# A change to a kernel

A Trainium2 kernel in raw Bass. Each change is traced through the code before it is run; then its result is given, and at the end why.

## The inputs

From the reference program:

~~~python
D_MODEL = 1024
BATCH = 1
SEQ = 1024
DEPTH = 2
DEC_BATCH = 1
DEC_SEQ = 256
PAST_LEN = 128
N_EVEN = (DEPTH + 1) // 2
N_ODD = DEPTH // 2
RW_HEADS = 8
RW_HEAD_DIM = 64
RW_WIDTH = RW_HEADS * RW_HEAD_DIM
RW_DECAY_RANK = 64
RW_ICLR_RANK = 64
RW_GATE_RANK = 128
RW_COLS = 3 * RW_WIDTH + 2 * RW_DECAY_RANK + 2 * RW_ICLR_RANK + RW_GATE_RANK
RW_GN_EPS = 64e-5
GD_HEADS = 4
GD_HEAD_DIM = 128
GD_WIDTH = GD_HEADS * GD_HEAD_DIM
GD_CONV = 5
GD_CHUNK = 64
GD_NORM_EPS = 1e-6
GD_COLS = 4 * GD_WIDTH + 4 * GD_HEADS
AB_COLS = RW_COLS + GD_COLS
AB_OUT = RW_WIDTH + GD_WIDTH
AT_Q_HEADS = 16
AT_KV_HEADS = 4
AT_GROUP = AT_Q_HEADS // AT_KV_HEADS
AT_HEAD_DIM = 64
AT_WINDOW = 128
AT_BLOCK = 128
AT_COLS = (AT_Q_HEADS + 2 * AT_KV_HEADS) * AT_HEAD_DIM
ROPE_DIM = AT_HEAD_DIM // 4
ROPE_THETA = 500000.0
N_EXPERTS = 32
N_GROUPS = 8
EXPERTS_PER_GROUP = N_EXPERTS // N_GROUPS
GROUP_SCORE_TOP = 2
TOP_K = 2
MOE_FF = 256
MOE_BLOCK = 128
ALPHA = (2 * DEPTH) ** 0.25
~~~

The reference program's inputs, by name, type and shape:

~~~text
x_prompt: float32 [1, 1024, 1024]
x_sample: float32 [1, 256, 1024]
c_prompt: float32 [1, 1024]
c_sample: float32 [1, 1024]
ada_w: float32 [2, 2, 1024, 3072]
ada_b: float32 [2, 2, 3072]
ln_g: float32 [2, 2, 1024]
ln_b: float32 [2, 2, 1024]
ab_w_in: float32 [1, 1024, 3984]
rw_mu: float32 [1, 1920]
rw_w0: float32 [1, 2, 512]
rw_w_up: float32 [1, 2, 64, 512]
rw_a0: float32 [1, 2, 512]
rw_a_up: float32 [1, 2, 64, 512]
rw_g_up: float32 [1, 128, 512]
rw_k_k: float32 [1, 512]
rw_k_a: float32 [1, 512]
rw_r_k: float32 [1, 8, 64]
rw_gn_g: float32 [1, 512]
rw_gn_b: float32 [1, 512]
gd_conv: float32 [1, 5, 1536]
gd_A_log: float32 [1, 2, 4]
gd_dt_bias: float32 [1, 2, 4]
gd_norm_g: float32 [1, 128]
ab_w_out: float32 [1, 1024, 1024]
at_w_in: float32 [1, 1024, 1536]
at_sink: float32 [1, 16]
at_w_out: float32 [1, 1024, 1024]
router_w: float32 [1024, 32]
router_bias: float32 [32]
moe_w_gate: float32 [2, 32, 1024, 256]
moe_w_up: float32 [2, 32, 1024, 256]
moe_w_down: float32 [2, 32, 256, 1024]
~~~

## The kernel

This version passes the check below. Parts that the changes do not touch are left out, as marked.

~~~python
import math
from contextlib import ExitStack
import concourse.bass as bass
import numpy as np
from concourse import mybir
F32 = mybir.dt.float32
I32 = mybir.dt.int32
U32 = mybir.dt.uint32
ALU = mybir.AluOpType
ACT = mybir.ActivationFunctionType
AX = mybir.AxisListType
ds = bass.ds
P = 128
D = 1024
KC = D // P
S_PROMPT, S_SAMPLE = 1024, 256
T = S_PROMPT + S_SAMPLE
TILES = T // P
TP = S_PROMPT // P
# ... lines 20 to 29 left out
AT_H, AT_KV, AT_N = 16, 4, 64
# ... lines 31 to 33 left out
E, GROUPS, PER = 32, 8, 4
# ... lines 35 to 40 left out
for _name, _w in [("ones", P), ("before", P), ("rank", 64), ("lane", P), ("steps", BLOCKS + 1), ("ident", P), ("diag2", P), ("half", 1), ("bias", 7),
# ... lines 42 to 44 left out
    CONST[_name] = slice(_at, _at + _w)
# ... lines 46 to 49 left out
def constant_tables():
# ... lines 51 to 60 left out
    c[:, CONST["bias"].start + 6] = -0.25 * DECAY * P
    c[:, CONST["unit"]] = (np.arange(32)[None, None, :] == 4 * np.arange(8)[None, :, None] + (s % 4)[:, :, None]).reshape(P, -1)
    c[:, CONST["eye4"]] = np.eye(4).reshape(1, -1)
    for d in range(2):
# ... lines 65 to 67 left out
        for n, step in enumerate((-0.5 * DECAY * (incl - 0.5).sum(0), -0.5 * DECAY * (strict - 0.5).sum(0),
                                  0.5 * DECAY * (incl - 0.5).sum(0))):
            c[:, CONST["bias"].start + 3 * d + n] = step
# ... lines 71 to 89 left out
        band[n, :, P:2 * P] = 0
        if n < 2:
            band[n, :, 2 * P:] = np.where(k <= q, 0, NEG)
    which = [0] + [1] * (TP - 2) + [2] + [0] + [1] * (TILES - TP - 2) + [2]
    tokens = np.concatenate([np.arange(last * P - 1, first * P - 1, -1) for first, last in SEQ_TILES]).reshape(TILES, P).T
    back = np.stack([tokens * CHUNKS * P // GD_W + (RWC * P // GD_W + n) for n in range(3)] + [T + tokens], 1).astype(np.int32)
    return {"const_f": c, "const_rope": rope, "const_back": np.ascontiguousarray(back),
            "const_tok": (np.arange(P)[:, None] + P * np.arange(TILES)[None, :]).astype(np.float32),
            "const_band": band[which]}
class Phase:
    def __init__(self, nc, name):
        self.nc, self.name, self.sems, self.ctx = nc, name, [], ExitStack()
    def sb(self, name, shape, dt=F32):
        return self.ctx.enter_context(self.nc.sbuf_tensor(f"{self.name}__{name}", shape, dt))
    def banks(self, n=8):
        return [self.ctx.enter_context(self.nc.psum_tensor(f"{self.name}__bank{b}", [P, 512], F32)) for b in range(n)]
    def sem(self, name):
        s = self.nc.alloc_semaphore(f"{self.name}__{name}")
        self.sems.append(s)
        return s
    def __enter__(self):
        return self
    def __exit__(self, *exc):
        if exc[0] is None:
            nums = sorted(s.num for s in self.sems)
            assert nums == list(range(nums[0], nums[-1] + 1))
            self.nc.clear_and_free_semaphores(range(nums[0], nums[-1] + 1))
            self.nc.all_engine_barrier()
        self.ctx.close()
        return False
class Chain:
    def __init__(self, eng, sem, per=0, base=0):
        self.eng, self.sem, self.per, self.base, self.n, self.i = eng, sem, per, base, 0, 0
    def turn(self, i):
        self.i, self.n = i, 0
    def end(self):
        assert self.n == self.per, f"{self.sem.name}: {self.n} links a turn, not {self.per}"
    def __call__(self, ins):
        self.n += 1
        ins.then_inc(self.sem, 1)
# ... lines 130 to 206 stand in the diff
PAD = 2
SAMPLE0 = PAD + S_PROMPT + 2 * PAD
ZW = SAMPLE0 + S_SAMPLE + PAD
SPAN = ZW - 2 * PAD
def column_of(c):
    if c < RWC:
        return c * P
    if c < LOW0:
        return (c + 3) * P
    return (c - 16) * P if c < AB0 else AB0 * P
def input_projection(nc, a):
    x_dram, mod, zt, zf = a["x_in"], a["mod"], a["zt"], a["zf"]
    w_dram = a["ab_w_in"][0].rearrange("(k p) n -> p k n", p=P)
    GR = ((0, 512), (512, 512), (1024, 256))
    with Phase(nc, "inp") as ph:
        ident = ph.sb("ident", [P, P])
        hT = ph.sb("hT", [P, KC, T])
        x = ph.sb("x", [P, 2, D])
        scol = ph.sb("scol", [P, 2, 2, KC])
        w = ph.sb("w", [P, 2, KC, P])
        z = ph.sb("z", [P, 2, ZW])
        cb = ph.sb("cb", [P, 2, T])
        tb = ph.sb("tb", [P, 2, TILES, P])
        mu = ph.sb("mu", [P, 15])
        half_mu = ph.sb("half_mu", [P, 15])
        keep = ph.sb("keep", [P, 15])
        taps = ph.sb("taps", [P, 5, 12])
        acc = ph.sb("acc", [P, 2, ZW])
        sqs = ph.sb("sqs", [P, TILES, P])
        rn = ph.sb("rn", [P, TILES])
        power = ph.sb("power", [P, TILES])
        bank = ph.banks(8)
        zbank = ((bank[0], bank[1], bank[2]), (bank[3], bank[4], bank[5]))
        tbank = (bank[6], bank[7], bank[6])
        cst, xt, ht, prep, vec = (ph.sem(n) for n in ("cst", "x_turned", "hT_ready", "prep", "vec"))
        x_loaded = (ph.sem("x_loaded0"), ph.sem("x_loaded1"))
        w_loaded = (ph.sem("w_loaded0"), ph.sem("w_loaded1"))
        stored = (ph.sem("stored0"), ph.sem("stored1"))
        z_mm, z_ev, cb_ready, conv, tr_mm, t_ev, nvec = (
            ph.sem(n) for n in ("z_mm", "z_ev", "cb_ready", "conv", "tr_mm", "t_ev", "vec_norm"))
# ... lines 247 to 251 left out
        with nc.Block() as block:
            @block.sync
            def _(sp):
                sp.dma_start(ident[:], a["const_f"][:, CONST["ident"]]).then_inc(cst, 16)
                for q in range(2):
                    for part in range(2):
                        sp.dma_start(scol[:, q, part], mod[0, q, part * D:(part + 1) * D].rearrange("(k p) -> p k", p=P),
# ... lines 259 to 264 left out
                with sp.Fori(0, TILES // 2) as p:
                    for j in range(2):
                        at = sp.snap(2 * p + (j + 1))
                        row = sp.snap((2 * p + j) * P)
                        sp.wait_ge(xt, at)
                        sp.dma_start(x[:, j], x_dram[ds(row, P), :]).then_inc(x_loaded[j], 16)
                sp.sem_inc(stored[0], 16)
                sp.sem_inc(stored[1], 16)
                def store(c, j):
                    at, col = (3 * c + 6, c * P) if isinstance(c, int) else (sp.snap(3 * c + 6), sp.snap(c * P))
                    sp.wait_ge(t_ev, at)
                    sp.dma_start(zt[:, ds(col, P)].rearrange("(t p) f -> p t f", p=P), tb[:, j]).then_inc(stored[j], 16)
                with sp.Fori(0, CONV0 // 2) as p:
# ... lines 278 to 282 left out
                with sp.Fori(CONV0 // 2 + 4, LOW0 // 2) as p:
# ... lines 284 to 290 left out
                for j in range(2):
                    sp.wait_ge(stored[j], 16 * (CHUNKS // 2 + 1))
# ... lines 293 to 295 left out
            def _(pe):
                pe.wait_ge(cst, 16 * 11)
                pe.sem_inc(xt, 2)
                with pe.Fori(0, TILES // 2) as p:
# ... lines 300 to 309 left out
                def project(c, j, pair):
                    pe.wait_ge(w_loaded[j], 16 * pair + 16)
# ... lines 312 to 329 left out
                with pe.Fori(0, CHUNKS // 2 - 1) as p:
# ... lines 331 to 338 left out
            def _(act):
# ... lines 340 to 348 left out
                def turned(c, j, pair):
                    act.wait_ge(stored[j], 16 * pair + 16)
# ... lines 351 to 366 left out
                with act.Fori(0, RWC // 2) as p:
# ... lines 368 to 370 left out
                with act.Fori(CONV0 // 2, GATE0 // 2) as p:
# ... lines 372 to 375 left out
                with act.Fori(GATE0 // 2, LOW0 // 2) as p:
# ... lines 377 to 392 left out
            def _(dve):
# ... lines 394 to 397 left out
                link = Chain(dve, vec, 3)
# ... lines 399 to 403 left out
                for q, (first, last) in enumerate(SEQ_TILES):
                    with dve.Fori(first // 2, last // 2) as p:
                        for j in range(2):
                            dve.wait_ge(xt, 2 * p + (j + 3))
                            at = dve.snap((2 * p + j) * P)
                            for k in range(KC):
                                ins = nc.vector.tensor_scalar(hT[:, k, ds(at, P)],
# ... lines 411 to 415 left out
                def shift(c, j, m, step, signal, last, n_last):
# ... lines 417 to 419 left out
                    nc.vector.tensor_tensor(acc[:, 0, 0:SPAN], z[:, j, PAD - 1:PAD - 1 + SPAN],
                                            z[:, j, PAD + 1:PAD + 1 + SPAN], ALU.add).then_inc(vec, 1)
                    dve.wait_ge(vec, step + 1)
                    nc.vector.tensor_scalar(acc[:, 1, 0:SPAN], z[:, j, PAD:PAD + SPAN], keep[:, m], None,
                                            ALU.mult).then_inc(vec, 1)
                    dve.wait_ge(vec, step + 2)
                    for n, (lo, hi, out) in enumerate(((0, S_PROMPT, 0), (SAMPLE0 - PAD, SAMPLE0 - PAD + S_SAMPLE, S_PROMPT))):
                        nc.vector.scalar_tensor_tensor(cb[:, j, out:out + hi - lo], acc[:, 0, lo:hi], half_mu[:, m],
                                                       acc[:, 1, lo:hi], ALU.mult, ALU.add).then_inc(signal if n else vec, 1)
                with dve.Fori(0, RWC // 2) as p:
                    for j in range(2):
                        shift(2 * p + j, j, ds(dve.snap(2 * p + j), 1), 6 * p + (3 * j + 3),
# ... lines 432 to 440 left out
                def head_scale(c):
                    j, n = c % 2, c - CONV0
                    dve.wait_ge(rooted, n + 1)
                    nc.vector.scalar_tensor_tensor(tb[:, j], tb[:, j], GD_N ** -0.5 if n < GD_H else 1.0,
                                                   rn[:].unsqueeze(2).broadcast_to([P, TILES, P]), ALU.mult, ALU.mult).then_inc(normed_r, 1)
                    dve.wait_ge(normed_r, n + 1)
                nlink = Chain(dve, nvec)
                for c in range(CONV0, GATE0):
# ... lines 449 to 453 left out
                    nc.vector.tensor_scalar(acc[:, 0, 0:SPAN], z[:, j, 0:SPAN], tap[0], None, ALU.mult).then_inc(vec, 1)
                    for k in range(1, 4):
                        dve.wait_ge(vec, step + k)
                        nc.vector.scalar_tensor_tensor(acc[:, k % 2, 0:SPAN], z[:, j, k:k + SPAN], tap[k],
                                                       acc[:, (k - 1) % 2, 0:SPAN], ALU.mult, ALU.add).then_inc(vec, 1)
                    dve.wait_ge(vec, step + 4)
                    for n, (lo, hi, out) in enumerate(((0, S_PROMPT, 0), (SAMPLE0 - PAD, SAMPLE0 - PAD + S_SAMPLE, S_PROMPT))):
                        nc.vector.scalar_tensor_tensor(cb[:, j, out:out + hi - lo], z[:, j, lo + 4:hi + 4], tap[4],
                                                       acc[:, 1, lo:hi], ALU.mult, ALU.add).then_inc(conv if n else vec, 1)
# ... lines 463 to 466 left out
                shift(LOW0, 0, slice(12, 13), steps, conv, conv, 13)
                shift(LOW0 + 1, 1, slice(13, 14), steps + 3, cb_ready, conv, 14)
                dve.wait_ge(zf_stored[0], 16)
                shift(LOW0 + 2, 0, slice(14, 15), steps + 6, conv, cb_ready, LOW0 + 4)
            @block.gpsimd
            def _(pool):
                for first, last, shift in ((0, RWC, 0), (RWC, LOW0, 3 * P)):
                    if first:
                        for c in range(first, first + 10):
                            pool.wait_ge(z_mm, 3 * c + 3)
                            pool.dma_start(w[:, c % 2], w_dram[:, :, column_of(c):column_of(c) + P]).then_inc(w_loaded[c % 2], 16)
# ... lines 478 to 482 left out
                    with pool.Fori(first // 2, last // 2) as p:
                        for j in range(2):
                            at = pool.snap(6 * p + (3 * j + 3))
                            col = pool.snap((2 * p + j) * P + shift)
                            pool.wait_ge(z_mm, at)
                            pool.dma_start(w[:, j], w_dram[:, :, ds(col, P)]).then_inc(w_loaded[j], 16)
                for c in range(LOW0, CHUNKS):
                    n = P if c < AB0 else 4 * GD_H
                    pool.wait_ge(z_mm, 3 * c + 3)
                    pool.dma_start(w[:, c % 2, :, 0:n], w_dram[:, :, column_of(c):column_of(c) + n]).then_inc(w_loaded[c % 2], 16)
# ... lines 493 to 498 left out
def per_head(col, n):
    return col.unsqueeze(2).broadcast_to([P, col.shape[1], n])
# ... lines 501 to 503 left out
class BlockSolve:
    PAD = 132
    def __init__(self, ph, unit, eye4, strict4=None):
        self.unit, self.eye4, self.strict4 = unit, eye4, strict4
        self.S = ph.sb("S_diag", [P, 8, 32])
        self.N = ph.sb("N_lane", [P, 8 * self.PAD])
# ... lines 510 to 519 left out
    def corner(self, dve, link, d):
        N, D, m = self.N, self.Dinv, self.small
        (r0, c0), (r1, c1), (r2, c2) = ((2, 1), (1, 0), (2, 0)) if d == 0 else ((0, 1), (1, 2), (0, 2))
        row, col, edge = (3, 0, (3, 0)) if d == 0 else (0, 3, (0, 3))
        corners = view(N, 0, (self.PAD, 8), (32, 4), (1, 4))
        if self.strict4 is not None:
            link(dve.tensor_tensor(corners, corners, self.strict4.rearrange("p (a b) -> p a b", a=4).unsqueeze(1).broadcast_to([P, 8, 4, 4]),
                                   ALU.mult))
        link(dve.tensor_tensor(view(D, 0, (16, 8), (4, 4), (1, 4)), corners,
                               self.eye4.rearrange("p (a b) -> p a b", a=4).unsqueeze(1).broadcast_to([P, 8, 4, 4]), ALU.add))
        link(dve.tensor_tensor(m[:, :, 0:2], view(N, 32 * r0 + c0, (self.PAD, 8), (33, 2)),
                               view(N, 32 * r1 + c1, (self.PAD, 8), (33, 2)), ALU.mult))
        link(dve.tensor_tensor(view(D, 4 * r2 + c2, (16, 8), (5, 2)), m[:, :, 0:2],
                               view(N, 32 * r2 + c2, (self.PAD, 8), (33, 2)), ALU.add))
        link(dve.tensor_tensor(m[:, :, 0:2], view(N, 32 * row + 1, (self.PAD, 8), (1, 2)),
                               view(D, 4 + col, (16, 8), (4, 2)), ALU.mult))
        link(dve.tensor_reduce(m[:, :, 2], m[:, :, 0:2], AX.X, ALU.add))
        link(dve.tensor_tensor(view(D, 4 * edge[0] + edge[1], (16, 8)), m[:, :, 2],
                               view(N, 32 * edge[0] + edge[1], (self.PAD, 8)), ALU.add))
        link(dve.tensor_tensor(view(self.prod, 0, (16, 8), (4, 4), (1, 4)), view(D, 0, (16, 8), (4, 4), (1, 4)),
                               self.unit[:, 0:4].unsqueeze(1).unsqueeze(1).broadcast_to([P, 8, 4, 4]), ALU.mult))
        link(dve.tensor_reduce(view(self.X[d], 0, (36, 8), (1, 4)), view(self.prod, 0, (16, 8), (4, 4), (1, 4)), AX.X, ALU.add))
    def rows(self, dve, link, d, n):
        block, c0, s0 = (n, 0, 0) if d == 0 else (7 - n, 8 - n, 32 - 4 * n)
        X, W, at = self.X[d], self.W, 32 * c0 + 4 * block
        wide = view(self.prod, 0, (4 * n * n, 4), (4 * n, n), (1, 4 * n))
        link(dve.tensor_tensor(wide, view(self.N, 128 * block + s0, (32, 4), (0, n), (1, 4 * n)),
                               view(X, 32 * c0 + s0, (0, 4), (32, n), (1, 4 * n)), ALU.mult))
        link(dve.tensor_reduce(view(W, at, (1, 4), (32, n)), wide, AX.X, ALU.add))
        narrow = view(self.prod, 0, (4 * n, 4), (4, n), (1, 4))
        link(dve.tensor_tensor(narrow, view(self.Dinv, 16 * block, (4, 4), (0, n), (1, 4)),
                               view(W, at, (0, 4), (32, n), (1, 4)), ALU.mult))
        link(dve.tensor_reduce(view(X, at, (1, 4), (32, n)), narrow, AX.X, ALU.add))
def quad(b):
    return slice(32 * b, 32 * b + 32)
def rwkv_mixer(nc, a):
# ... lines 556 to 558 left out
    with Phase(nc, "rwkv") as ph:
# ... lines 560 to 587 left out
        X = ph.sb("X", [P, 2, 8, P])
# ... lines 589 to 596 left out
        bank = ph.banks(8)
        def const(name):
            return cf[:, CONST[name].start - C0:CONST[name].stop - C0]
        ident, bias = const("ident"), const("bias")
# ... lines 601 to 608 left out
        hp, x_mm, x_ev, pre_mm, u_mm, u_ev, y_mm, y_ev, h_mm, h_read, h_done, y_st, vec, vec_s, cleared = (
            ph.sem(n) for n in ("state_scaled", "x_mm", "x_ev", "y_pre_mm", "u_mm", "u_ev", "out_mm", "out_ev", "state_mm",
                                "state_read", "state_done", "y_stored", "vec", "vec_solve", "cleared"))
# ... lines 612 to 621 left out
        def lower(d):
            return (1, 0, slice(64, 128), slice(0, 64)) if d == 0 else (0, 1, slice(0, 64), slice(64, 128))
        with nc.Block() as block:
            @block.sync
            def _(sp):
# ... lines 627 to 655 left out
                for n in range(4):
                    sp.dma_start(a["y_rows"][E * P:, n * 256:(n + 1) * 256].rearrange("(n p) c -> p n c", p=P),
                                 zero[:].unsqueeze(1).broadcast_to([P, OVER, 256])).then_inc(zero_st, 16)
# ... lines 659 to 670 left out
            def _(pe):
# ... lines 672 to 691 left out
                def turned(i, which):
                    for n in which:
# ... lines 694 to 702 left out
                def products(i, kind, pairs):
# ... lines 704 to 710 left out
                    for q in pairs:
                        for e in range(2):
                            if kind == 1 and q == 2:
                                pe.wait_ge(prod_ev, 8 * i + (3 if e else 1))
                            part = slice(64 * e, 64 * e + 64)
# ... lines 716 to 827 left out
            def _(act):
# ... lines 829 to 891 left out
                def gates(i):
# ... lines 893 to 896 left out
                    for w in range(2):
                        act.wait_ge(raw, 2 * i + (w + 1))
                        act.activation(th[:, w], bank[6 + w][:], ACT.Tanh, scale=0.5).then_inc(th_r, 1)
                def decays(i):
# ... lines 901 to 904 left out
                    act.activation(dec[:, 2], bank[7][:], ACT.Exp, bias=bias[:, 3 * d + 1:3 * d + 2]).then_inc(dec_r, 1)
                    act.activation(dec[:, 0], bank[6][:], ACT.Exp, bias=bias[:, 3 * d:3 * d + 1]).then_inc(dec_r, 1)
                    act.activation(dec[:, 1], bank[6][:], ACT.Exp, bias=bias[:, 3 * d + 2:3 * d + 3], scale=-1.0).then_inc(dec_r, 1)
# ... lines 908 to 910 left out
                    act.activation(ec[:, i % 5], bank[3][:, 0:4], ACT.Exp, bias=bias[:, 6:7]).then_inc(ec_r, 1)
                for s in range(-4, NT):
# ... lines 913 to 919 left out
                    if have(s):
                        act.wait_ge(u_mm, s + 1)
                        act.activation(Un[:], bank[1][:], ACT.Copy, scale=-1.0).then_inc(u_ev, 1)
# ... lines 923 to 944 left out
            def _(pool):
# ... lines 946 to 951 left out
                pool.memset(solve.N[:], 0.0).then_inc(cleared, 1)
# ... lines 953 to 978 left out
            def _(dve):
# ... lines 980 to 1001 left out
                def masked(i, kind):
# ... lines 1003 to 1008 left out
                    for q in (0, 2):
                        for e in range(2):
                            dst = (BP[:, i % 3, e, q:q + 2] if kind == 0 else KP[:, i % 2, e, q:q + 2])
                            dve.wait_ge(prod, 8 * i + (4 * kind + q + e + 1))
                            dve.tensor_tensor(dst.rearrange("p q a t -> p q (a t)"), heads(product_bank(kind, e, q)[:], 256),
                                              const(mask).unsqueeze(1).broadcast_to([P, 2, 256]), ALU.mult).then_inc(prod_ev, 1)
# ... lines 1015 to 1051 left out
                def block_solve(i, d):
                    dve.wait_ge(stacked, 4 * i + 4)
                    dve.transpose(view(solve.N, 0, (1, 1024)), view(solve.S, 0, (1, 32), (32, 8), (0, 4))).then_inc(n_read, 1)
# ... lines 1055 to 1091 left out
def deltanet_mixer(nc, a):
# ... lines 1093 to 1096 left out
    with Phase(nc, "delta") as ph:
# ... lines 1098 to 1114 left out
        W = ph.sb("W", [P, 2, GD_W])
# ... lines 1116 to 1122 left out
        X = ph.sb("X", [P, 2, 8, P])
# ... lines 1124 to 1126 left out
        bank = ph.banks(8)
# ... lines 1128 to 1134 left out
        vec, vec_s, cleared, grow, dd_e, tr, tr_ev, prod, prod_ev, stacked, n_read, solved, placed = (ph.sem(n) for n in (
# ... lines 1136 to 1151 left out
        with nc.Block() as block:
# ... lines 1153 to 1329 left out
            def _(act):
                by_d = lambda t: t.rearrange("p (i d h) -> p d i h", d=2, h=4)
                act.wait_ge(ab_l, 16 * 3)
                act.activation(neg_a[:], neg_a[:], ACT.Exp).then_inc(e_r, 1)
                act.wait_ge(x_r, 1)
                act.activation(t8[:, 1], t8[:, 1], ACT.Exp, scale=-1.0).then_inc(e_r, 1)
                act.activation(t8[:, 2], t8[:, 2], ACT.Exp, scale=-1.0).then_inc(e_r, 1)
# ... lines 1337 to 1341 left out
                act.activation(eg[:, 0:2], gc[:], ACT.Exp).then_inc(eg_r, 1)
                act.wait_ge(small, 1)
                act.activation(eg[:, 2], eg[:, 2], ACT.Exp).then_inc(eg_r, 1)
# ... lines 1345 to 1347 left out
                def spread(i):
                    if i > 0:
                        act.wait_ge(grow, 2 * i)
                    act.activation(gb[:], g[:, 8 * i:8 * i + 8].unsqueeze(2).broadcast_to([P, 8, P]), ACT.Copy).then_inc(gb_r, 1)
                def decays(i):
                    if i > 0:
                        act.wait_ge(prod_ev, 4 * i)
                    for d in range(2):
                        act.wait_ge(grow, 2 * i + d + 1)
                        for h in range(4):
                            act.activation(DD[:, 4 * d + h, :], bank[6 + d][:, h * P:(h + 1) * P], ACT.Exp,
                                           bias=col(shift, i, 4 * d + h)).then_inc(dd_e, 1)
# ... lines 1360 to 1379 left out
                def stack(i):
# ... lines 1381 to 1383 left out
                    for b in range(4):
                        act.activation(solve.S[quad(b)], BP[quad(b), i % 3, :, 0, quad(b)], ACT.Copy, scale=-1.0).then_inc(stacked, 1)
                def level5(i):
                    if i > 0:
                        act.wait_ge(x64_mm, 3 * i)
                    for e in range(2):
                        act.wait_ge(y5_mm, 2 * i + e + 1)
                        for n in range(2):
                            r, c = 2 * n + 1, 2 * n
                            act.activation(Y5[quad(r), 4 * e:4 * e + 4, quad(c)], heads(bank[4 + e][quad(r), :], P)[:, :, quad(c)],
                                           ACT.Copy, scale=-1.0).then_inc(y5_ev, 1)
# ... lines 1395 to 1405 left out
                def level6(i):
# ... lines 1407 to 1409 left out
                    act.activation(Y6[64:128], heads(bank[6][64:128, :], 64), ACT.Copy, scale=-1.0).then_inc(y6_ev, 1)
# ... lines 1411 to 1413 left out
                def solved_copy(i):
# ... lines 1415 to 1417 left out
                    for d in range(2):
                        act.wait_ge(w_mm, 2 * i + d + 1)
                        for h in range(4):
                            act.activation(W2[:, d, h * P:(h + 1) * P], bank[d][:, h * P:(h + 1) * P], ACT.Copy,
                                           scale=col(keep, i, 4 * d + h)).then_inc(w2_ev, 1)
# ... lines 1423 to 1448 left out
            def _(pool):
# ... lines 1450 to 1452 left out
                pool.memset(solve.N[:], 0.0).then_inc(cleared, 1)
# ... lines 1454 to 1494 left out
            def _(dve):
# ... lines 1496 to 1516 left out
                dve.tensor_tensor(g[:].rearrange("p (i c) -> p i c", c=8), t8[:, 0].rearrange("p (i c) -> p i c", c=8),
                                  neg_a[:].unsqueeze(1).broadcast_to([P, TILES, 8]), ALU.mult).then_inc(g_r, 1)
# ... lines 1519 to 1544 left out
                def masked(i):
# ... lines 1546 to 1549 left out
                    for n, b in enumerate((4, 5, 7, 6)):
                        dve.wait_ge(prod, 4 * i + n + 1)
                        dve.tensor_tensor(BP[:, i % 3, 2 * n:2 * n + 2], bank[b][:].rearrange("p (h a t) -> p h a t", h=2, a=2),
                                          DD[:, 2 * n:2 * n + 2].unsqueeze(2).broadcast_to([P, 2, 2, P]), ALU.mult).then_inc(prod_ev, 1)
# ... lines 1554 to 1575 left out
                def block_solve(i):
                    dve.wait_ge(stacked, 4 * i + 4)
                    dve.transpose(view(solve.N, 0, (1, 1024)), view(solve.S, 0, (1, 32), (32, 8), (0, 4))).then_inc(n_read, 1)
# ... lines 1579 to 1615 left out
def close_mixer(nc, a, layer):
    x_in, x_out, h_out = a["x_in" if layer == 0 else "x_mid2"], a["x_mid"], a["h_rows"]
    w_dram = (a["ab_w_out"] if layer == 0 else a["at_w_out"])[0]
    m = 2 * layer
    NT, W = TILES, TILES * E
    HN = RW_H + GD_H
    with Phase(nc, f"close{layer}") as ph:
# ... lines 1623 to 1673 left out
        bank = ph.banks(8)
        cst, ln_l, w_l, router_l, grow_l, cols_r, vec, vec_a, vec_c, own = (ph.sem(n) for n in (
# ... lines 1676 to 1690 left out
        with nc.Block() as block:
            @block.sync
            def _(sp):
# ... lines 1694 to 1699 left out
                def load(i):
                    r, row = i % 3, slice(i * P, (i + 1) * P)
                    if layer == 0:
                        if i > 2:
                            sp.wait_ge(cat_r, i - 2)
                        sp.dma_start(yo[:, r, 0], a["rw_y"][:, row, :].rearrange("d p c -> p d c")).then_inc(heads_l[r], 16)
                        sp.dma_start(yo[:, r, 1], a["gd_o"][:, row, :].rearrange("d p c -> p d c")).then_inc(heads_l[r], 16)
                        sp.dma_start(bon[:, r], a["rw_bonus"][:, row, :].rearrange("d p c -> p d c"),
                                     allow_slow_non_contiguous=True).then_inc(heads_l[r], 16)
                        sp.dma_start(v[:, r], a["zt"][row, 2 * RW_W:3 * RW_W]).then_inc(heads_l[r], 16)
                        sp.dma_start(og[:, r], a["zt"][row, GATE0 * P:LOW0 * P]).then_inc(heads_l[r], 16)
                        sp.dma_start(glow[:, r], a["zf"][2 * P:3 * P, row]).then_inc(heads_l[r], 16)
                    else:
                        if i > 2:
                            sp.wait_ge(cat_tr, 2 * (i - 2))
                        sp.dma_start(cat[:, r], a["at_o"][row, :]).then_inc(heads_l[r], 16)
                    if i > 2:
                        sp.wait_ge(x2_r, i - 2)
                    sp.dma_start(x[:, r], x_in[row, :]).then_inc(x_l[r], 16)
                load(0)
                sp.dma_start(w_out[:], w_dram.rearrange("(k p) n -> p k n", p=P)).then_inc(w_l, 16)
# ... lines 1721 to 1736 left out
            def _(pe):
# ... lines 1738 to 1789 left out
                pe.wait_ge(w_l, 16)
# ... lines 1791 to 1818 left out
            def _(act):
# ... lines 1820 to 1835 left out
                def normalise(i):
# ... lines 1837 to 1840 left out
                    for n in range(RW_H):
                        act.activation(yn[:, j, 64 * n:64 * n + 64], yo[:, r, 0, 0, 64 * n:64 * n + 64], ACT.Identity,
                                       scale=hs[:, j, n:n + 1], bias=nm[:, j, 1, n:n + 1]).then_inc(yn_r, 1)
                def copy_cat(i):
                    if i > 1:
                        act.wait_ge(out_mm, 2 * (i - 1))
                    for c in range(2):
                        act.wait_ge(cat_tr, 2 * i + c + 1)
                        act.activation(catT[:, i % 2, 4 * c:4 * c + 4].rearrange("p k t -> p (k t)"), bank[c][:], ACT.Copy,
                                       scale=ng[:, 0:1] if c == 1 and layer == 0 else 1.0).then_inc(cat_ev, 1)
                def norm_rows(i):
# ... lines 1852 to 1857 left out
                    act.activation(n_[:, i % 2], x2[:], ACT.Identity, scale=mv[:, i % 2, 2:3], bias=mv[:, i % 2, 3:4]).then_inc(n_r, 1)
                def shifted(i):
# ... lines 1860 to 1863 left out
                    for k in range(KC):
                        ins = act.activation(hT[:, i % 2, k], bank[4 + k // 4][:, (k % 4) * P:(k % 4 + 1) * P], ACT.Identity,
                                             scale=gcol[:, q, 0, k:k + 1], bias=gcol[:, q, 1, k:k + 1])
# ... lines 1867 to 1894 left out
                act.activation(sc[:, 0], bank[6][:, 0:W], ACT.Exp, scale=-1.0).then_inc(sg, 1)
            @block.vector
            def _(dve):
# ... lines 1898 to 1928 left out
                def joined(i):
# ... lines 1930 to 1942 left out
                    for n in range(GD_H):
                        cols = slice(P * n, P * n + P)
# ... lines 1945 to 1948 left out
                def residual(i):
# ... lines 1950 to 1952 left out
                    for c in range(2):
                        cols = slice(c * 512, (c + 1) * 512)
                        dve.wait_ge(out_mm, 2 * i + c + 1)
                        dve.tensor_tensor(x2[:, cols], bank[2 + c][:], grow[:, q, cols], ALU.mult).then_inc(taken, 1)
# ... lines 1957 to 1986 left out
                def route():
# ... lines 1988 to 2006 left out
                    pick = per_head(r8[:, 2], PER)
# ... lines 2008 to 2115 left out
def experts(nc, a, layer):
    wg, wu, wd = (a[n][layer] for n in ("moe_w_gate", "moe_w_up", "moe_w_down"))
    with Phase(nc, f"moe{layer}") as ph:
# ... lines 2119 to 2129 left out
        bank = ph.banks(8)
# ... lines 2131 to 2134 left out
        w_l = [ph.sem(f"gate_up_loaded{j}") for j in range(2)]
# ... lines 2136 to 2146 left out
        with nc.Block() as block:
            @block.sync
            def _(sp):
                sp.dma_start(ident[:], a["const_f"][:, CONST["ident"]]).then_inc(cst, 16)
                def body(first, count):
                    with sp.Fori(first // 2, (first + count) // 2) as p:
                        for j in range(2):
                            e = sp.snap(2 * p + j) if first == 0 else sp.value_load(blk[0:1, ds(2 * p + (j - E), 1)], min_val=0, max_val=E - 1)
                            at = sp.snap(2 * p + (j + 1))
                            sp.wait_ge(gu_mm, at)
                            sp.dma_start(wgu[:, j, :, 0, :], wg[ds(e, 1)].rearrange("a (k p) n -> p (a k) n", p=P)).then_inc(w_l[j], 16)
                            sp.dma_start(wgu[:, j, :, 1, :], wu[ds(e, 1)].rearrange("a (k p) n -> p (a k) n", p=P)).then_inc(w_l[j], 16)
                both_sections(sp, body)
            @block.gpsimd
            def _(pool):
                def body(first, count):
                    with pool.Fori(first // 2, (first + count) // 2) as p:
                        for j in range(2):
                            pool.wait_ge(x_tr, 2 * p + (j + 1))
                            pool.tensor_copy(idxc[:, j], idx[:, ds(pool.snap(2 * p + j), 1)]).then_inc(idx_c, 1)
# ... lines 2167 to 2172 left out
            def _(pe):
# ... lines 2174 to 2183 left out
                def gate_up(b, j, p):
                    pe.wait_ge(w_l[j], 32 * p + 32)
# ... lines 2186 to 2227 left out
            def _(act):
# ... lines 2229 to 2244 left out
                def load_down(b, j):
# ... lines 2246 to 2248 left out
                    act.dma_start(wdn[:, j], wd[ds(e, 1)].rearrange("a (k p) n -> p (a k) n", p=P)).then_inc(wd_l[j], 16)
                def store(b, j, p, ahead=True):
# ... lines 2251 to 2255 left out
                    row = b * P if isinstance(b, int) else act.snap(b * P)
                    act.wait_ge(y_ev[0], b + 2)
                    act.wait_ge(y_ev[1], b + 2)
                    act.dma_start(a["y_rows"][ds(row, P), :], y[:, j]).then_inc(y_st[j], 16)
# ... lines 2260 to 2308 left out
def combine(nc, a, layer):
    m = 2 * layer + 1
    with Phase(nc, f"comb{layer}") as ph:
# ... lines 2312 to 2320 left out
        rows_l, rows_free, in_free, vec, own, step, idx_c, idx_s, var_r, root, out_r = (ph.sem(n) for n in (
            "rows_loaded", "rows_free", "inputs_free", "vec", "own", "step", "idx_copied", "idx_waited", "var_ready", "root", "out_ready"))
        x_l = [ph.sem(f"x_loaded{j}") for j in range(2)]
        y_l = [ph.sem(f"y_loaded{j}") for j in range(2)]
        st = [ph.sem(f"stored{j}") for j in range(2)]
        with nc.Block() as block:
            @block.sync
            def _(sp):
                for q, (lo, hi) in enumerate(SEQ_TILES):
# ... lines 2330 to 2333 left out
                    with sp.Fori(lo // 2, hi // 2) as p:
                        for j in range(2):
                            at = sp.snap(2 * p + (j + 1))
                            row = sp.snap((2 * p + j) * P)
                            sp.wait_ge(in_free, at)
                            sp.dma_start(x[:, j], a["x_mid"][ds(row, P), :]).then_inc(x_l[j], 16)
# ... lines 2340 to 2352 left out
            def _(act):
                act.sem_inc(st[0], 16)
                act.sem_inc(st[1], 16)
                for q, (lo, hi) in enumerate(SEQ_TILES):
                    with act.Fori(lo // 2, hi // 2) as p:
                        for j in range(2):
                            act.wait_ge(var_r, 2 * p + (j + 1))
                            act.activation(mv[:, 2:3], mv[:, 2:3], ACT.Sqrt).then_inc(root, 1)
                            row = act.snap(2 * p * P + (j - lo) * P if layer else 2 * p * P + j * P)
# ... lines 2362 to 2402 left out
def combine_project(nc, a):
    NT = TILES
    with Phase(nc, "cq") as ph:
# ... lines 2406 to 2424 left out
        bank = ph.banks(8)
        dest, gates = a["dest"], a["gates"]
        rows_l, cols_l, w_l, zeroed, z_st, own, vec, vec_n, weighed, t_r, var_r, root, rec_r, n_r, out_r = (ph.sem(n) for n in (
# ... lines 2428 to 2437 left out
        with nc.Block() as block:
# ... lines 2439 to 2531 left out
            def _(act):
# ... lines 2533 to 2552 left out
                def store(i):
                    j = i % 2
                    for c in range(3):
                        act.wait_ge(tr, 3 * i + c + 1)
                        dst = (qT[:, j, 0:4], qT[:, j, 4:8], kT[:, j])[c]
                        act.activation(dst.rearrange("p k t -> p (k t)"), bank[5 + c][:], ACT.Copy,
                                       scale=AT_N ** -0.5 if c < 2 else 1.0).then_inc(tr_ev, 1)
# ... lines 2560 to 2660 left out
def window_attention(nc, a):
    W3 = 3 * P
    with Phase(nc, "attn") as ph:
# ... lines 2664 to 2676 left out
        bank = ph.banks(8)
        cst, in_free, s_mm, m_r, n_r, e_r, t_mm, o_mm, es_in, es_r, o_r, done, vec, init, step = (ph.sem(n) for n in (
# ... lines 2679 to 2682 left out
        st = ph.sem("stored")
        cleared = ph.sem("queries_cleared")
        with nc.Block() as block:
            @block.sync
            def _(sp):
# ... lines 2688 to 2690 left out
                for q, (lo, hi) in enumerate(SEQ_TILES):
                    with sp.Fori(lo // 2, hi // 2) as p:
                        for j in range(2):
                            at = sp.snap(2 * p + (j + 1))
# ... lines 2695 to 2737 left out
            def _(act):
                act.sem_inc(st, 16)
                act.sem_inc(t_ev[1], 1)
                with act.Fori(0, TILES // 2) as p:
                    for j in range(2):
# ... lines 2743 to 2756 left out
                        row = act.snap(i * P)
# ... lines 2758 to 2854 left out
~~~

## The check

Each version is built for the chip and then run in the instruction-level simulator with its race detector on. The run must end, and the outputs must be finite and agree with the reference within bounds. A version can fail by a data race, a semaphore race, a deadlock, NaN or inf, wrong values, a read of memory that it has not written, or a refusal by the build. The simulator fills memory that was never written with NaN and refuses most reads of bytes that still belong to an earlier tile.

## Change 1, to the kernel above

~~~diff
--- before.py
+++ after.py
@@ -130,77 +130,105 @@
         self.eng.wait_ge(self.sem, self.i * self.per + (self.base + self.n))
 def ada_modulation(nc, a):
     N = 3 * D // 512
+    NB = 4 * N
+    G = NB // 4
     w_dram = a["ada_w"].rearrange("l s (k p) n -> (l s) p k n", p=P)
     b_dram = a["ada_b"].rearrange("l s n -> (l s) n")
     with Phase(nc, "ada") as ph:
         c_col = ph.sb("c_col", [P, KC, 2])
         c_exp = ph.sb("c_exp", [P, KC, 2])
         c_silu = ph.sb("c_silu", [P, KC, 2])
-        w = ph.sb("w", [P, 2, KC, 512])
-        bias = ph.sb("bias", [2, 3 * D])
-        row = ph.sb("row", [2, 3 * D])
-        bank = ph.banks(2)
-        c_loaded, w_loaded0, w_loaded1 = ph.sem("c_loaded"), ph.sem("w_loaded0"), ph.sem("w_loaded1")
-        w_loaded = (w_loaded0, w_loaded1)
-        b_loaded, exp_done, silu_done = ph.sem("b_loaded"), ph.sem("exp_done"), ph.sem("silu_done")
-        mm_done, row_done, stored, vec = ph.sem("mm_done"), ph.sem("row_done"), ph.sem("stored"), ph.sem("vec")
+        pick = ph.sb("pick", [P, 2, 2])
+        w = ph.sb("w", [P, 3, KC, 512])
+        wv = ph.sb("wv", [P, 2, KC, 512])
+        acc = ph.sb("acc", [P, 2, 2, 512])
+        bias = ph.sb("bias", [2, 4, 3 * D])
+        row = ph.sb("row", [2, 2, 3 * D])
+        bank = ph.banks(8)
+        c_loaded, b_loaded, exp_done, silu_done, picked, mm_done, row_done, stored, vec, acc_v, acc_r = (ph.sem(n) for n in (
+            "c_loaded", "b_loaded", "exp_done", "silu_done", "picked", "mm_done", "row_done", "stored", "vec", "vec_acc", "acc_ready"))
+        w_l = [ph.sem(f"w_loaded{j}") for j in range(3)]
+        wv_l = [ph.sem(f"wv_loaded{j}") for j in range(2)]
+        def block_of(i):
+            return w_dram[i // N, :, :, (i % N) * 512:(i % N + 1) * 512]
         with nc.Block() as block:
             @block.sync
             def _(sp):
                 for q, src in enumerate((a["c_prompt"], a["c_sample"])):
                     sp.dma_start(c_col[:, :, q], src.rearrange("a (k p) -> p (a k)", p=P),
                                  allow_slow_non_contiguous=True).then_inc(c_loaded, 16)
-                with sp.Fori(0, 4) as m:
-                    for n in range(N):
-                        i = m * N + n
-                        at = sp.snap(i + 1)
-                        which = sp.snap(m)
-                        sp.wait_ge(mm_done, at)
-                        sp.dma_start(w[:, n % 2], w_dram[ds(which, 1), :, :, n * 512:(n + 1) * 512].rearrange(
-                            "a p k n -> p (a k) n")).then_inc(w_loaded[n % 2], 16)
+                for g in range(G):
+                    if g > 1:
+                        sp.wait_ge(acc_r, g - 1)
+                    sp.dma_start(wv[:, g % 2], block_of(4 * g + 3)).then_inc(wv_l[g % 2], 16)
+                    for j in range(3):
+                        if g > 0:
+                            sp.wait_ge(mm_done, 4 * (g - 1) + j + 1)
+                        sp.dma_start(w[:, j], block_of(4 * g + j)).then_inc(w_l[j], 16)
             @block.scalar
             def _(act):
+                act.dma_start(bias[:], b_dram.unsqueeze(0).broadcast_to([2, 4, 3 * D])).then_inc(b_loaded, 16)
                 act.wait_ge(c_loaded, 32)
-                nc.scalar.activation(c_exp[:], c_col[:], ACT.Exp, scale=-1.0).then_inc(exp_done, 1)
-                with act.Fori(0, 4) as m:
-                    act.wait_ge(row_done, m * N + 1)
-                    act.dma_start(bias[:], b_dram[ds(m, 1), :].broadcast_to([2, 3 * D])).then_inc(b_loaded, 16)
-                    act.wait_ge(row_done, m * N + N + 1)
-                    act.dma_start(a["mod"][ds(m, 1)].rearrange("a s n -> (a s) n"), row[:]).then_inc(stored, 16)
-                act.wait_ge(stored, 16 * 5)
+                act.activation(c_exp[:], c_col[:], ACT.Exp, scale=-1.0).then_inc(exp_done, 1)
+                for m in range(4):
+                    act.wait_ge(row_done, N * (m + 1))
+                    act.dma_start(a["mod"][m], row[:, m % 2]).then_inc(stored, 16)
+                act.wait_ge(stored, 16 * 4)
             @block.vector
             def _(dve):
-                link = Chain(dve, vec, 2)
+                link = Chain(dve, vec)
+                add = Chain(dve, acc_v)
+                dve.memset(pick[:], 0.0).then_inc(picked, 1)
+                dve.wait_ge(picked, 1)
+                for q in range(2):
+                    dve.memset(pick[:, q, q:q + 1], 1.0).then_inc(picked, 1)
                 dve.wait_ge(exp_done, 1)
-                link(nc.vector.tensor_scalar(c_exp[:], c_exp[:], 1.0, None, ALU.add))
-                link(nc.vector.reciprocal(c_exp[:], c_exp[:]))
-                nc.vector.tensor_tensor(c_silu[:], c_col[:], c_exp[:], ALU.mult).then_inc(silu_done, 1)
-                dve.sem_inc(row_done, 1)
-                dve.sem_inc(stored, 16)
-                with dve.Fori(0, 4) as m:
-                    dve.wait_ge(b_loaded, m * 16 + 16)
-                    dve.wait_ge(stored, m * 16 + 16)
-                    for n in range(N):
-                        dve.wait_ge(mm_done, m * N + (n + 3))
-                        cols = slice(n * 512, (n + 1) * 512)
-                        nc.vector.tensor_tensor(row[:, cols], bank[n % 2][0:2, :], bias[:, cols],
-                                                ALU.add).then_inc(row_done, 1)
+                link(dve.tensor_scalar(c_exp[:], c_exp[:], 1.0, None, ALU.add))
+                link(dve.reciprocal(c_exp[:], c_exp[:]))
+                dve.tensor_tensor(c_silu[:], c_col[:], c_exp[:], ALU.mult).then_inc(silu_done, 1)
+                dve.wait_ge(silu_done, 1)
+                dve.wait_ge(b_loaded, 16)
+                def evict(i):
+                    m, n = divmod(i, N)
+                    cols = slice(n * 512, (n + 1) * 512)
+                    if n == 0 and m > 1:
+                        dve.wait_ge(stored, 16 * (m - 1))
+                    dve.wait_ge(mm_done, i + 1)
+                    dve.tensor_tensor(row[:, m % 2, cols], bank[i % 8][0:2, :], bias[:, m, cols], ALU.add).then_inc(row_done, 1)
+                for g in range(G):
+                    dve.wait_ge(wv_l[g % 2], 16 * (g // 2) + 16)
+                    if g > 1:
+                        dve.wait_ge(mm_done, 4 * (g - 1))
+                    for q in range(2):
+                        add(dve.tensor_scalar(acc[:, g % 2, q], wv[:, g % 2, 0], c_silu[:, 0, q:q + 1], None, ALU.mult))
+                    for k in range(1, KC):
+                        for q in range(2):
+                            add(dve.scalar_tensor_tensor(acc[:, g % 2, q], wv[:, g % 2, k], c_silu[:, k, q:q + 1], acc[:, g % 2, q],
+                                                         ALU.mult, ALU.add))
+                    dve.sem_inc(acc_r, 1)
+                    for i in range(max(4 * g - 1, 0), 4 * g + 3):
+                        evict(i)
+                evict(NB - 1)
             @block.tensor
             def _(pe):
                 pe.wait_ge(silu_done, 1)
-                pe.sem_inc(mm_done, 2)
-                with pe.Fori(0, 4) as m:
-                    for n in range(N):
-                        i = m * N + n
-                        pe.wait_ge(w_loaded[n % 2], m * (16 * N // 2) + 16 * (n // 2 + 1))
-                        if n >= 2:
-                            pe.wait_ge(row_done, i)
-                        else:
-                            pe.wait_ge(row_done, m * N + 1)
+                pe.wait_ge(picked, 3)
+                for g in range(G):
+                    for j in range(3):
+                        i = 4 * g + j
+                        pe.wait_ge(w_l[j], 16 * g + 16)
+                        if i >= 8:
+                            pe.wait_ge(row_done, i - 7)
                         for k in range(KC):
-                            mm = nc.tensor.matmul(bank[n % 2][0:2, :], c_silu[:, k, :], w[:, n % 2, k, :],
-                                                  start=k == 0, stop=k == KC - 1)
+                            mm = pe.matmul(bank[i % 8][0:2, :], c_silu[:, k, :], w[:, j, k, :], start=k == 0, stop=k == KC - 1)
                         mm.then_inc(mm_done, 1)
+                    i = 4 * g + 3
+                    pe.wait_ge(acc_r, g + 1)
+                    if i >= 8:
+                        pe.wait_ge(row_done, i - 7)
+                    for q in range(2):
+                        mm = pe.matmul(bank[i % 8][0:2, :], pick[:, q, :], acc[:, g % 2, q], start=q == 0, stop=q == 1)
+                    mm.then_inc(mm_done, 1)
 RWC = 12
 CONV0, GATE0, LOW0, AB0 = 12, 24, 28, 31
 CHUNKS = 32
~~~

### Trace

1. The diff in order.
 - Constants: N = 3·1024/512 = 6, NB = 24, G = 6.
 - Buffers: `pick`, `w` with three slots, `wv` with two, `acc` with two, `bias` holding all four rows, `row` with two slots, eight banks.
 - Semaphores: `picked`, `acc_v`, `acc_r`, `w_l[3]`, `wv_l[2]` are new; `stored` stays one semaphore; the credits on `row_done`, `stored`, `mm_done` go.
 - SP: unrolled weight loads. ACT: one bias load, four stores. DVE: `pick`, every fourth block multiplied on DVE, `evict`. PE: three full blocks and one two-matmul reduction per group.

2. Space and shapes. Per partition: `w` 48 KiB, `wv` 32, `acc` 8, `bias` 48, `row` 24, about 160 KiB plus small tiles. The Trainium skill's SBUF page gives about 208 KiB usable. `block_of(i)` is [P, 8, 512], matching `w[:, j]` and `wv[:, g % 2]`. `a["mod"][m]` is [2, 3072], matching `row[:, m % 2]`; `bias[:]` [2, 4, 3072] matches the broadcast source. Eight banks of [P, 512] fp32 fill PSUM exactly.

3. Are `pick` and `c_silu` written before use? The zero memset is waited for (`picked` >= 1), then two memsets write ones at [q, q], and PE waits for 3, the total. `Chain` with `per=0` waits for n after each link, so `c_exp` is in order. DVE itself waits `silu_done` >= 1 before taking `c_silu` as a [P, 1] scalar. All bytes are written before they are read.

4. Is the reduction right? For q=0, `pick[:, 0, :]` is (1, 0) in every partition, so row 0 gets the partition sum of acc 0 and row 1 gets zero, with start set. For q=1, (0, 1) adds zero to row 0 and the second sum to row 1. Both rows hold c_silu.T @ w for the block, and `start` on the first alone follows the accumulation rule.

5. Weight slots. `wv` for g=2 overwrites slot 0 after `acc_r` >= 1; `acc_r` rises only after the last `add` of g=0 has been waited for. At g=5 the wait is 4, meaning g=3 finished. `w[:, j]` at g=1 waits `mm_done` >= j+1, and at g=5 >= 17+j, so the matmul on block 16+j is done; PE completes matmuls in program order. `w_l[j]` >= 16g+16 and `wv_l` values 16,16,32,32,48,48 each have a single load in flight per semaphore, since the next load on that slot follows the consumer. Clean.

6. `acc` slots. At g=2 DVE waits `mm_done` >= 4, which is block 3, the reader of slot 0. At g=5 it waits 16, block 15, the reader of g=3's slot 1. PE waits `acc_r` >= g+1. In-place links on `acc` each wait through `acc_v`, up to 96. No unguarded pair.

7. PSUM banks. Block 8 reuses bank 0 after `row_done` >= 1, block 23 reuses bank 7 after 16, which is block 15's eviction. DVE reads bank i%8 only after `mm_done` >= i+1. At most eight blocks are outstanding, so PE and DVE never meet in one bank.

8. Can the engines lock up? At g, DVE sums first, needing `wv` of g and `mm_done` >= 4(g-1); then it evicts 4g-1 to 4g+2. Before group g, blocks through 4g-2 are evicted, so `row_done` is 4g-1; PE at 4g needs 4g-7 and at 4g+3 needs 4g-4. SP issues `wv` of g before the w loads of g, with `acc_r` g-1 as its only wait directly in front. g=0: blocks 0..2 evicted; g=1: 3..6; g=5: 19..22, then 23. No cycle appears, provided the stores proceed, and in its store loop ACT waits only for `row_done` 6, 12, 18, 24.

9. Now the stores. ACT runs `act.wait_ge(row_done, N * (m + 1))`, then `act.dma_start(a["mod"][m], row[:, m % 2]).then_inc(stored, 16)`, with no wait on `stored` until the end. At `row_done` = 6 store 0 is issued from slot 0; at 12 store 1 is issued from slot 1. DVE in `evict(12)` has m=2, n=0 and does `dve.wait_ge(stored, 16 * (m - 1))`, that is `stored` >= 16, then writes slot 0.

10. Does `stored` >= 16 prove store 0 read slot 0? Store 1 is issued once `evict(11)` completes, the very event after which DVE stands at this wait. Nothing orders store 1's issue behind the wait, and nothing makes ACT wait for store 0 before store 1. Both add to the same semaphore. The Trainium skill's DMA page states that completion is not FIFO per issuing engine, and that with two DMAs in flight on one semaphore a threshold for the first can pass on the second's increments. There a two-partition transfer uses few engines, with the remainder up to 16 written at once by the sequencer. So store 1's increments can meet the wait for store 0.

11. Same place at m=3: `evict(18)` waits `stored` >= 32 while stores 0, 1 and 2 can all have been issued (store 2 after `row_done` 18). Store 2's increments can stand in for part of store 1's. The removed code had a single `row`, and DVE waited `m * 16 + 16` before each m, so only one store was in flight when its threshold was tested; that ordering went with the hunk. The final `stored` >= 64 is the full total and is sound, as are `c_loaded` 32 and `b_loaded` 16.

12. Weighing. Space, values, banks, weight slots and progress close. The open place is `stored`, shared by two in-flight stores from alternate `row` slots: an ambiguous wait at `evict(12)`, with an overwrite of `row[:, 0]` under store 0's read as its consequence. The store 0 transfer will usually have finished in time, so values would probably come out right, but the missing order exists on every schedule and a race detector is expected to report it as a wait that different increments can meet. The memory race on `row` is the secondary form.

Verdict before the run: it fails with a semaphore race (chance of passing: 12 in 100).

### Result

The version failed with a semaphore race.

~~~text
SemaphoreRace: Activation (I-105) increments semaphore 107:ada__stored from 16 to 32 and is not ordered after DVE (I-288)'s wait for it >= 16, which can be met by Activation (I-103) (incremented it to 16) and also by this update: on hardware the wait may pass after either.
~~~

## Trying a fix

Steps 10 and 11 found it. Activation I-103 is store 0, I-105 store 1 taking `ada__stored` from 16 to 32, and DVE I-288 the >= 16 wait of `evict(12)`. A repair must order each store after the previous completion; one ACT wait covers both waits in `evict`.

~~~diff
--- before.py
+++ after.py
@@ -173,4 +173,6 @@
                 for m in range(4):
                     act.wait_ge(row_done, N * (m + 1))
+                    if m:
+                        act.wait_ge(stored, 16 * m)
                     act.dma_start(a["mod"][m], row[:, m % 2]).then_inc(stored, 16)
                 act.wait_ge(stored, 16 * 4)
~~~

Store m is now issued only after `stored` >= 16 * m, so its increments follow all those that the DVE waits for 16 and 32 count. The final 64 is unchanged. No deadlock arises: a started store needs nothing from another engine to finish, and both `row` slots stay in use. The remaining risk is a fault elsewhere in the change that the first message hid, since weight slots, banks and `acc` were checked only by reading. Chance of passing: 88 in 100.

The patched version passed the check.

The run confirms that one ACT wait removes the race; the patched version was not run on a chip. It cures the fault with more order than needed: no two stores can overlap, though the `row` slots differ. "A repair must order each store after the previous completion" is false: a semaphore per `row` slot, waited for in `evict` and at the end, would also do and keeps that overlap.

## Why change 1 failed

When a wait counts the increments of DMAs, as here, an increment that it did not count is safe only when it is ordered after the wait, or after the increments that the wait counted. The message applies this rule, and the Trainium skill's DMA page gives its ground: the completion of DMAs is not FIFO per issuing engine. Before the change, DVE's wait for `m * 16 + 16` ahead of each refill of the single `row` kept one store in flight.

On a chip (not run) the wait could pass early and DVE overwrite `row[:, 0]` while store 0 still reads it, sending wrong rows to `mod`. The hazard is real though the window is narrow.

The trace in hindsight. The forecast was right. Steps 9 and 10 decided it: no wait on `stored` between the stores, and one semaphore for both. Steps 9 to 11 hold. The first result settles the doubt about `evict(12)`; it does not report the one at `evict(18)`, nor a memory race on `row`. The patched version orders the increments for both waits and passed, which also bears out the trace's finding that the rest of the change is sound under the check.

To carry over. When a single buffer with one store in flight becomes two slots, check that each threshold on the store semaphore can be met only by the stores it stands for; the increments of a later store must be ordered after that wait, or after the increments that the wait counts, or go to another semaphore, such as one for each slot.
